# A change to a kernel

A Trainium2 kernel in Tile for eight cores. Each change is traced through the code before it is run; then its result is given, and at the end why.

## The inputs

From the reference program:

~~~python
D_MODEL = 1024
BATCH = 1
SEQ = 1024
DEPTH = 2
N_META = 16
HEAD_DIM = 64
A_Q_HEADS = D_MODEL // HEAD_DIM
A_KV_HEADS = A_Q_HEADS // 4
IDX_HEADS = 8
IDX_DIM = 64
B_HEADS = D_MODEL // HEAD_DIM
D_FF = 4 * D_MODEL
BLOCK = 128
TOPK_MAX = 256
ROPE_THETA = 10000.0
EPS = 1e-6
N_A = DEPTH // 2
N_B = DEPTH - N_A
A_Q_W = A_Q_HEADS * HEAD_DIM
A_KV_W = A_KV_HEADS * HEAD_DIM
IDX_Q_W = IDX_HEADS * IDX_DIM
A_SPLITS = (A_Q_W, A_Q_W + A_KV_W, A_Q_W + 2 * A_KV_W,
            A_Q_W + 2 * A_KV_W + IDX_Q_W, A_Q_W + 2 * A_KV_W + IDX_Q_W + IDX_DIM)
A_IN_W = A_SPLITS[-1] + IDX_HEADS
B_W = B_HEADS * HEAD_DIM
KV_IN_W = 2 * B_W + B_HEADS
kernel_name = "yoco_dsa_fox_hybrid"
_drawn_inputs = setup_float32
def setup_float32(seed: int = 0) -> dict:
    key = jax.random.key(0)
    ks = jax.random.split(key, 18)
    def dense(k, shape, fan_in, scale=1.0):
        return jax.random.normal(k, shape, jnp.float32) * (scale * fan_in ** -0.5)
    def gain(k, shape):
        return 1.0 + 0.02 * jax.random.normal(k, shape, jnp.float32)
    kv_kv = dense(ks[11], (D_MODEL, 2 * B_W), D_MODEL)
    kv_f = dense(ks[17], (D_MODEL, B_HEADS), D_MODEL, 0.25)
    return {
        "x": jax.random.normal(ks[0], (BATCH, SEQ, D_MODEL), jnp.float32),
        "meta_tokens": jax.random.normal(ks[1], (N_META, D_MODEL), jnp.float32),
        "attn_norm": gain(ks[2], (DEPTH, D_MODEL)),
        "mlp_norm": gain(ks[3], (DEPTH, D_MODEL)),
        "mlp_w1": dense(ks[4], (DEPTH, D_MODEL, D_FF), D_MODEL),
        "mlp_w2": dense(ks[5], (DEPTH, D_FF, D_MODEL), D_FF),
        "a_w_in": dense(ks[6], (N_A, D_MODEL, A_IN_W), D_MODEL),
        "a_q_gain": gain(ks[7], (N_A, HEAD_DIM)),
        "a_k_gain": gain(ks[8], (N_A, HEAD_DIM)),
        "a_w_out": dense(ks[9], (N_A, A_Q_W, D_MODEL), A_Q_W),
        "kv_norm": gain(ks[10], (D_MODEL,)),
        "kv_w": jnp.concatenate([kv_kv, kv_f], axis=1),
        "kv_f_bias": jax.random.uniform(ks[12], (B_HEADS,), jnp.float32, 1.0, 4.0),
        "kv_k_gain": gain(ks[13], (HEAD_DIM,)),
        "b_w_q": dense(ks[14], (N_B, D_MODEL, B_W), D_MODEL),
        "b_q_gain": gain(ks[15], (N_B, HEAD_DIM)),
        "b_w_out": dense(ks[16], (N_B, B_W, D_MODEL), B_W),
    }
def setup_float32(seed=0):
    import zlib
    import numpy as np
    out = dict(_drawn_inputs(seed))
    spreads = {}
    factors = {'attn_norm': 3.578,
     'a_q_gain': 8.0,
     'a_k_gain': 8.0,
     'kv_norm': 8.0,
     'kv_k_gain': 8.0,
     'b_q_gain': 8.0}
    for name, (base, spread) in spreads.items():
        noise = np.random.default_rng([zlib.crc32(name.encode()), seed]).standard_normal(out[name].shape)
        drawn = base * np.exp(spread * noise) if base else spread * noise
        out[name] = __import__('jax').numpy.asarray(drawn.astype(out[name].dtype))
    for name, factor in factors.items():
        out[name] = (out[name] * factor).astype(out[name].dtype)
    return out
def setup_inputs():
    return {k: jnp.asarray(v).astype(jnp.bfloat16) for k, v in setup_float32(0).items()}
~~~

## The kernel

This version passes the check below. Parts that the changes do not touch are left out, as marked.

~~~python
from contextlib import ExitStack
import numpy as np
from concourse import mybir
import concourse.bass as bass
F16 = mybir.dt.float16
BF = mybir.dt.bfloat16
F32 = mybir.dt.float32
ALU = mybir.AluOpType
ACT = mybir.ActivationFunctionType
AX = mybir.AxisListType
G8 = [list(range(8))]
DBG = None
# ... lines 13 to 17 left out
def _tables():
# ... lines 19 to 42 left out
    blk = np.kron(np.eye(2), np.ones((64, 64))).astype(np.float32) / 64.0
# ... lines 44 to 46 left out
def kernel(tc, ins, outs):
    nc = tc.nc
    V, S, PL, PE = nc.vector, nc.scalar, nc.gpsimd, nc.tensor
# ... lines 50 to 53 left out
    eye_d = nc.inline_tensor(np.eye(128, dtype=np.float32))
# ... lines 55 to 60 left out
    with ExitStack() as ctx:
# ... lines 62 to 67 left out
        def wload(dst, src, after=None):
            i = nc.sync.dma_start(out=dst, in_=src)
            if len(wchain) >= 2:
                dep(i, wchain[-2], "pace")
            if after is not None:
                dep(i, after, "gate")
            wchain.append(i)
            return i
        def wtile(pool="a"):
            return wpools[pool].tile([128, 4096], BF, name="w", tag="w")
# ... lines 78 to 82 left out
        eye = eyet[:]
        nc.scalar.dma_start(out=eye, in_=eye_d[:, :])
# ... lines 85 to 89 left out
        wI = wtile()
        wIv = wI[:].rearrange("p (c n) -> p c n", c=8)
        wrows = win[0].rearrange("(c p) n -> p c n", p=128)
        nc.sync.dma_start(out=wkiwi[:], in_=wrows[:, :, 2048:2120])
# ... lines 94 to 98 left out
        for hh in range(2):
            nc.sync.dma_start(out=wIv[:, :, 256 * hh : 256 * hh + 256], in_=wrows[:, :, 1536 + 256 * hh : 1792 + 256 * hh])
# ... lines 101 to 103 left out
        for i, ap in enumerate((ins["a_q_gain"][0:1, :], ins["a_k_gain"][0:1, :], ins["b_q_gain"][0:1, :], ins["kv_k_gain"].rearrange("(o d) -> o d", o=1))):
            nc.gpsimd.dma_start(out=grow[24 + i : 25 + i, :].rearrange("o (e d) -> o e d", e=2), in_=ap.unsqueeze(1).to_broadcast([1, 2, 64]))
        nc.gpsimd.dma_start(out=grow[0:16, :], in_=ins["mlp_norm"].rearrange("l (c p) -> (l c) p", p=128))
        nc.gpsimd.dma_start(out=grow[16:24, :], in_=ins["kv_norm"].rearrange("(c p) -> c p", p=128))
# ... lines 108 to 113 stand in the diff
        def load_w1(l, b, pool="a", after=None):
            t = wtile(pool)
            v = t[:].rearrange("p (c n) -> p c n", c=8)
            wload(v, ins["mlp_w1"][l].rearrange("(c p) n -> p c n", p=128)[:, :, 512 * b : 512 * b + 512], after)
            return v
        def load_w2(l, b, pool="a", after=None):
            t = wtile(pool)
# ... lines 121 to 126 stand in the diff
        V.memset(onesb[:], 1.0)
        onesf = pp.tile([128, 128], F32, name="onesf")
        V.memset(onesf[:], 1.0)
# ... lines 130 to 140 left out
        hT = pp.tile([128, 8, 130], F32, name="hT")
        xT = pp.tile([128, 8, 130], BF, name="xT")
        iot = pp.tile([128, 1040], F32, name="iot")
        def rsqrt_act(dst, src, n, scale=1.0, bias=None):
            S.activation(dst, src, ACT.Ln, scale=scale, bias=epst[:n, :] if bias is None else bias)
            S.activation(dst, dst, ACT.Exp, scale=-0.5)
        with tc.sbuf_pool(name="L0", bufs=1) as p0:
# ... lines 148 to 150 left out
            qhi = p0.tile([128, 16, 130], F16, name="qhi")
            q2 = p0.tile([68, 16, 130], F16, name="q2")
            B = p0.tile([128, 1040], BF, name="B")
            vmall = p0.tile([16, 256], F16, name="vmall")
            with tc.sbuf_pool(name="L0i", bufs=1) as pi, tc.psum_pool(name="psA", bufs=2) as ps:
                kiall = pi.tile([128, 8, 260], F16, name="kiall")
                kall = pi.tile([128, 8, 520], F16, name="kall")
                vall = pi.tile([128, 8, 256], F16, name="vall")
                with tc.collective(replica_groups=G8, shared_outs=[kiall[:], kall[:], vall[:], vmall[:]], sems=4) as cc:
                    wps = ps.tile([128, 512], F32, name="wps", tag="sm")
# ... lines 161 to 168 left out
                    gps = ps.tile([128, 16], BF, name="gps", tag="sm")
                    PE.transpose(gps[:], growA[:], eyeb[0:16, 0:16])
                    V.tensor_copy(gA[:], gps[:])
                    xps = ps.tile([128, 8, 128], BF, name="xps", tag="sm")
                    for c in range(8):
                        PE.transpose(xps[:, c, :], xn[:, c * 128 : (c + 1) * 128], eyeb[:])
                    xmps = ps.tile([128, 8, 2], BF, name="xmps", tag="sm")
# ... lines 176 to 179 left out
                    S.copy(xT[:, 4:8, 0:128], xps[:, 4:8, :])
                    xhl = pi.tile([128, 2, 8, 130], BF, name="xhl")
                    for c in range(8):
                        S.activation(xhl[:, 0, c, :], xT[:, c, :], ACT.Copy, scale=gA[:, c : c + 1])
                        V.scalar_tensor_tensor(xhl[:, 1, c, :], xT[:, c, :], gA[:, c : c + 1], xhl[:, 0, c, :], ALU.mult, ALU.subtract)
                    vr = pi.tile([128, 2, 2], F32, name="vr")
                    V.tensor_scalar(vr[:, 0, :], s2[:], 1.0 / 1024.0, EPS, ALU.mult, ALU.add)
                    S.activation(vr[:, 1, :], vr[:, 0, :], ACT.Ln)
                    S.activation(vr[:, 1, :], vr[:, 1, :], ACT.Exp, scale=-0.5)
# ... lines 189 to 191 left out
                    V.tensor_scalar(nt[:], nt[:], -0.5, 1.5, ALU.mult, ALU.add)
# ... lines 193 to 195 left out
                    for w_ in range(2):
                        V.tensor_scalar(dgv[:, w_, 0:128], eye, vr[:, w_, 0:1], None, ALU.mult)
                        V.tensor_scalar(dgv[0:2, w_, 128:130], eyet[0:2, 0:2], vr[0:2, w_, 1:2], None, ALU.mult)
                    vps = ps.tile([128, 2, 130], F32, name="vps", tag="sm")
# ... lines 200 to 203 left out
                    def proj(dst, w, col0, ncol, n):
                        for c in range(8):
                            for hl in range(2):
                                PE.matmul(dst, lhsT=w[:, c, col0 : col0 + ncol], rhs=xhl[:, hl, c, 0:n], start=c == 0 and hl == 0, stop=c == 7 and hl == 1)
                    kips = ps.tile([64, 130], F32, name="kips", tag="sm")
# ... lines 209 to 211 left out
                    kirot = ps.tile([64, 130], F32, name="kirot", tag="sm")
# ... lines 213 to 216 left out
                    V.tensor_tensor(kib[:], kirot[:], cst[0:64, 1, :], ALU.mult)
                    V.tensor_tensor(kia[:], kia[:], kib[:], ALU.add)
                    kicat = pi.tile([128, 2, 130], F16, name="kicat")
# ... lines 220 to 226 stand in the diff
                    for c in range(8):
                        for hl in range(2):
                            PE.matmul(wips[:], lhsT=xhl[:, hl, c, 0:128], rhs=wkiwi[:, c, 64:72], start=c == 0 and hl == 0, stop=c == 7 and hl == 1)
                    aw = pi.tile([128, 8], F32, name="aw")
# ... lines 231 to 236 stand in the diff
                        qips = ps.tile([128, 128], F32, name="qips", tag="sm")
                        proj(qips[:], wIv, 128 * j, 128, 128)
                        qi32 = pi.tile([128, 128], F32, name="qi32", bufs=2)
                        S.copy(qi32[:], qips[:])
                        qirot = ps.tile([128, 128], F32, name="qirot", tag="sm")
# ... lines 242 to 244 left out
                        qib = pi.tile([128, 128], F32, name="qib", bufs=2)
                        V.tensor_tensor(qib[:], qirot[:], cst[:, 1, 0:128], ALU.mult)
                        V.tensor_tensor(qia[:], qia[:], qib[:], ALU.add)
# ... lines 248 to 279 stand in the diff
                    for b in range(2):
                        wload(wO[b][:].rearrange("p (c n) -> p c n", c=4), ins["a_w_out"][0].rearrange("(c p) n -> p c n", p=128)[:, 4 * b : 4 * b + 4, :])
                    w1 = [load_w1(0, b) for b in range(8)]
                    w2 = []
                    gps2 = ps.tile([128, 28], BF, name="gps2", tag="sm")
                    PE.transpose(gps2[:], grow[:], eyeb[0:28, 0:28])
                    S.copy(gB[:], gps2[:])
                    PL.iota(iot[:], [[1, 1040]], base=0, channel_multiplier=0, allow_small_or_imprecise_dtypes=True)
                    PL.memset(vaug[:], 1.0)
                    PL.tensor_scalar(eyeeps[:], eye, EPS, 1.0, ALU.mult, ALU.mult)
                    def qk(j0, nch, w, g, tag):
                        raw = pi.tile([128, 4, 130], F32, name="raw" + tag, tag="raw", bufs=2)
                        sqt = pi.tile([128, 4, 130], F32, name="sqt" + tag, tag="sqt", bufs=1)
                        scl = pi.tile([128, 4, 130], F32, name="scl" + tag, tag="scl", bufs=2)
                        for a in range(0, nch, 2):
                            qps = ps.tile([128, 2, 130], F32, name="qps", tag="sm")
                            for j in range(j0 + a, j0 + a + 2):
                                proj(qps[:, j - j0 - a, :], w[j // 4], 128 * (j % 4), 128, 130)
                            S.activation(sqt[:, a : a + 2, :], qps[:], ACT.Square)
                            S.activation(raw[:, a : a + 2, :], qps[:], ACT.Copy, scale=g)
                            st = ps.tile([128, 2, 130], F32, name="nst", tag="sm")
                            PE.matmul(st[:], lhsT=blk, rhs=sqt[:, a : a + 2, :], start=True, stop=False)
                            PE.matmul(st[:], lhsT=eyeeps[:], rhs=vbc.unsqueeze(1).to_broadcast([128, 2, 130]), start=False, stop=True)
                            S.activation(scl[:, a : a + 2, :], st[:], ACT.Ln)
                            S.activation(scl[:, a : a + 2, :], scl[:, a : a + 2, :], ACT.Exp, scale=-0.5)
                            PL.tensor_tensor(raw[:, a : a + 2, :], raw[:, a : a + 2, :], scl[:, a : a + 2, :], ALU.mult)
                            rt = ps.tile([128, 2, 130], F32, name="nrt", tag="sm")
                            PE.matmul(rt[:], lhsT=perm, rhs=raw[:, a : a + 2, :], start=True, stop=True)
                            S.copy(scl[:, a : a + 2, :], rt[:])
                            PL.tensor_tensor(raw[:, a : a + 2, :], raw[:, a : a + 2, :], cst[:, 0:1, :].to_broadcast([128, 2, 130]), ALU.mult)
                            PL.tensor_tensor(scl[:, a : a + 2, :], scl[:, a : a + 2, :], cst[:, 1:2, :].to_broadcast([128, 2, 130]), ALU.mult)
                            PL.tensor_tensor(raw[:, a : a + 2, :], raw[:, a : a + 2, :], scl[:, a : a + 2, :], ALU.add)
                        return raw[:, 0:nch, :]
                    g8 = pi.tile([128, 1], F32, name="g8")
                    S.activation(g8[:], gB[:, 24:25], ACT.Copy, scale=0.125)
                    kr = qk(0, 2, [wKVv], gB[:, 25:26], "k")
                    kcat = pi.tile([128, 4, 130], F16, name="kcat")
                    for e in range(2):
                        PL.tensor_copy(kcat[0:64, e::2, :], kr[64 * e : 64 * e + 64, :, :])
                        V.tensor_tensor(kcat[64:128, e::2, :], kr[64 * e : 64 * e + 64, :, :], kcat[0:64, e::2, :], ALU.subtract)
                    inc = cc.remote_dma_broadcast_einops(kall[:], kcat[:].rearrange("p g t -> p (g t)"), remote_sem=cc.sems[1], repeat="R p f -> S p R f")
# ... lines 321 to 323 left out
                    for (dst, a, b, n, col) in ((vs, 0, 128, 128, 0), (vms, 128, 130, 2, 1)):
                        vp = ps.tile([128, 256], F32, name="vp", tag="sm")
                        for c in range(8):
                            for hl in range(2):
                                PE.matmul(vp[0:n, :], lhsT=xhl[:, hl, c, a:b], rhs=wKVv[:, c, 256:512], start=c == 0 and hl == 0, stop=c == 7 and hl == 1)
                        S.activation(dst[:], vp[0:n, :], ACT.Copy, scale=vr[0:n, 1, col : col + 1])
                    inc = cc.remote_dma_broadcast_einops(vall[:], vs[:], remote_sem=cc.sems[2], repeat="R (k i) f -> S (R i) k f", sizes=dict(k=8, i=16))
# ... lines 331 to 344 stand in the diff
                V.tensor_reduce(lo[:], acc, AX.X, ALU.min)
                sc = pi.tile([128, 1048], F32, name="sc")
                V.memset(sc[:, 1040:1048], 3e30)
                mx = pi.tile([128, 1], F32, name="mx")
                V.tensor_tensor_reduce(out=sc[:, 0:1040], in0=acc, in1=cb[:], scale=1.0, scalar=-3e38, op0=ALU.add, op1=ALU.max, accum_out=mx[:])
                w0 = pi.tile([128, 1], F32, name="w0")
                V.tensor_tensor(w0[:], mx[:], lo[:], ALU.subtract)
                V.tensor_scalar(w0[:], w0[:], 1.0001, 1e-20, ALU.mult, ALU.add)
                wst = pi.tile([128, NIT, 2], F32, name="wst")
                wk1 = pi.tile([128, NIT, 2], F32, name="wk1")
                for it in range(NIT):
                    f = 3.0 ** -(it + 1)
                    PL.memset(wst[:, it, 0:1], f)
                    PL.memset(wst[:, it, 1:2], 2 * f)
                    PL.memset(wk1[:, it, :], f)
# ... lines 360 to 362 left out
                V.tensor_scalar(tt[:], wst[:, 0, :], lo[:], None, ALU.add)
                jA = pi.tile([128, 1040], BF, name="jA", tag="jk", bufs=2)
                jB = pi.tile([128, 1040], BF, name="jB", tag="jk", bufs=2)
                for it in range(NIT):
                    cnt = pi.tile([128, 2], F32, name="cnt", tag="cnt", bufs=2)
                    V.tensor_scalar(jA[:], sc[:, 0:1040], tt[:, 0:1], -256.0, ALU.is_lt, ALU.add, accum_out=cnt[:, 0:1])
                    S.activation(jB[:], sc[:, 0:1040], ACT.Sign, scale=-1.0, bias=tt[:, 1:2], accum_out=cnt[:, 1:2])
# ... lines 370 to 372 left out
                    if it + 1 < NIT:
                        tt = pi.tile([128, 2], F32, name="tt", tag="tt", bufs=2)
                        V.tensor_scalar(tt[:], wst[:, it + 1, :], step[:], lo[:], ALU.add, ALU.add)
                    lo2 = pi.tile([128, 1], F32, name="lo2", tag="lo2", bufs=2)
                    V.tensor_tensor(lo2[:], lo[:], step[:], ALU.add)
                    lo = lo2
                hi = pi.tile([128, 1], F32, name="hi")
                V.tensor_scalar(hi[:], lo[:], wk1[:, NIT - 1, 0:1], rwt[:, 2:3], ALU.add, ALU.min)
                m1 = pi.tile([128, 1040], BF, name="m1")
                chi = pi.tile([128, 1], F32, name="chi")
                V.tensor_scalar(m1[:], sc[:, 0:1040], hi[:], 0.0, ALU.is_ge, ALU.add, accum_out=chi[:])
                mw = pi.tile([128, 1040], BF, name="mw", tag="jk", bufs=2)
                PL.tensor_scalar(mw[:], m1[:], -NEG, NEG, ALU.mult, ALU.add)
                V.scalar_tensor_tensor(sc[:, 0:1040], m1[:], -2e30, sc[:, 0:1040], ALU.mult, ALU.add)
# ... lines 387 to 389 left out
                V.tensor_scalar(r8[:], chi[:], -1.0, 256.0, ALU.mult, ALU.add)
                V.tensor_tensor(r8[:], r8[:], rwt[:, 1:2], ALU.min)
                g8v = pi.tile([128, 8], F32, name="g8v")
                V.tensor_scalar(g8v[:], iot[:, 0:8], r8[:], 6e30, ALU.is_ge, ALU.mult)
                V.scalar_tensor_tensor(v8[:], g8v[:], -3e30, v8[:], ALU.add, ALU.max)
# ... lines 395 to 400 stand in the diff
                PL.tensor_copy(vaug[0:16, 0, :, 0:64], vmall[:].rearrange("p (g d) -> p g d", g=4))
                S.copy(eyeh[:], eye)
                S.activation(neyeb[:], eye, ACT.Copy, scale=-1.0)
                S.copy(blkb[:], blk)
                S.copy(fb[:], fbb[:])
# ... lines 406 to 408 left out
            with tc.sbuf_pool(name="L0a", bufs=2) as pa, tc.psum_pool(name="psB", bufs=2) as ps:
                k2 = pa.tile([68, 4, 1040], F16, name="k2", bufs=1)
                V.memset(k2[64:68, :, :], 64.0)
                for g in range(4):
                    S.copy(k2[0:64, g, :], kT[0:64, g, :])
                eye4 = pa.tile([128, 4, 128], BF, name="eye4", bufs=1)
                V.tensor_copy(eye4[:], eyeb[:].unsqueeze(1).to_broadcast([128, 4, 128]))
                junk = pa.tile([128, 1024], BF, name="junk", bufs=1)
                def max_pass(g):
                    m4 = pa.tile([128, 4], F32, name="m4")
                    msp = ps.tile([128, 4, 16], F32, name="msp", tag="st", bufs=6)
                    for hh in range(4):
                        PE.matmul(msp[:, hh, :], lhsT=qhi[:, 4 * g + hh, 0:128], rhs=kT[:, g, 0:16], start=True, stop=True)
                    mt = pa.tile([128, 4, 16], F32, name="mt")
                    V.tensor_tensor(mt[:], msp[:], B[:, 0:16].unsqueeze(1).to_broadcast([128, 4, 16]), ALU.add)
                    mt2 = pa.tile([128, 4], F32, name="mt2")
                    V.tensor_reduce(mt2[:], mt[:], AX.X, ALU.max)
                    for hh in range(4):
                        for a in range(2):
                            sp = ps.tile([128, 512], F32, name="sp", tag="st", bufs=6)
# ... lines 429 to 434 stand in the diff
                    V.tensor_scalar(mh[:], mb[:], -1.0 / 64.0, None, ALU.mult)
                    mtp = ps.tile([4, 128], F16, name="mtp", tag="st", bufs=6)
                    PE.transpose(mtp[:], mh[:], eyeh[:])
                    V.tensor_tensor(q2[64:68, 4 * g : 4 * g + 4, 0:128], mtp[:].unsqueeze(1).to_broadcast([4, 4, 128]), eyet[0:4, 0:4].unsqueeze(2).to_broadcast([4, 4, 128]), ALU.mult)
                def attend(g):
                    pv = ps.tile([128, 4, 128], F32, name="pv", tag="pv", bufs=2)
                    for ch in range(9):
                        j = ch - 1
                        c0 = 0 if ch == 0 else 16 + 128 * j
                        nk = 16 if ch == 0 else 128
                        q0 = 0 if ch == 0 else 16 * j
                        st = ps.tile([128, 4, 128], F32, name="st", tag="st", bufs=6)
                        sv = st[0:nk, :, q0:128]
                        PE.matmul(sv, lhsT=kT[:, g, c0 : c0 + nk], rhs=qhi[:, 4 * g : 4 * g + 4, q0:128], start=True, stop=False)
                        PE.matmul(sv, lhsT=B[:, c0 : c0 + nk], rhs=eye4[:, :, q0:128], start=False, stop=False)
                        PE.matmul(sv, lhsT=k2[:, g, c0 : c0 + nk], rhs=q2[:, 4 * g : 4 * g + 4, q0:128], start=False, stop=True)
# ... lines 451 to 456 stand in the diff
                    for e in range(2):
                        V.tensor_tensor(oT[64 * e : 64 * e + 64, 2 * g : 2 * g + 2, 0:128], pv[0:64, e::2, :], rl4[:, e::2, :], ALU.mult)
                def meta_queries():
                    mm = pa.tile([8, 16], F32, name="mm")
                    V.tensor_scalar(mm[:], iot[0:8, 0:16], rwt[0:8, 3:4], NEG, ALU.is_gt, ALU.mult)
                    qmh = pa.tile([128, 32], F16, name="qmh")
                    V.tensor_copy(qmh[:].rearrange("p (h t) -> p h t", t=2), qhi[:, :, 128:130])
                    qml = pa.tile([64, 32], F16, name="qml")
                    V.tensor_copy(qml[:].rearrange("p (h t) -> p h t", t=2), q2[0:64, :, 128:130])
# ... lines 466 to 469 left out
                    sm = pa.tile([8, 4, 16], F32, name="sm")
                    V.tensor_tensor(sm[:], psm[:], mm[:].unsqueeze(1).to_broadcast([8, 4, 16]), ALU.add)
                    mxm = pa.tile([8, 4], F32, name="mxm")
                    V.tensor_reduce(mxm[:], sm[:], AX.X, ALU.max)
                    V.tensor_tensor(sm[:], sm[:], mxm[:].unsqueeze(2).to_broadcast([8, 4, 16]), ALU.subtract)
                    S.activation(sm[:], sm[:], ACT.Exp)
                    V.tensor_reduce(mxm[:], sm[:], AX.X, ALU.add)
                    V.reciprocal(mxm[:], mxm[:])
                    pmn = pa.tile([8, 4, 16], F16, name="pmn")
                    V.tensor_tensor(pmn[:], sm[:], mxm[:].unsqueeze(2).to_broadcast([8, 4, 16]), ALU.mult)
# ... lines 480 to 484 left out
                    pvm = ps.tile([64, 4, 4, 2], F32, name="pvm", tag="st", bufs=6)
                    for g in range(4):
# ... lines 487 to 501 stand in the diff
                    op = ps.tile([128, 2, 130], F32, name="op", tag="st", bufs=6)
                    for dd in range(2):
                        for c in range(8):
                            PE.matmul(op[:, dd, :], lhsT=wO[c // 4][:].rearrange("p (c n) -> p c n", c=4)[:, c % 4, 128 * (a + dd) : 128 * (a + dd) + 128], rhs=oT[:, c, :], start=c == 0, stop=c == 7)
                    V.tensor_tensor(hT[:, a : a + 2, :], op[:], xT[:, a : a + 2, :], ALU.add)
        if DBG:
            DBG(tc, "hT0", hT[:])
        def rstd_bc(pool, ps, n, tag):
            sqb = pool.tile([128, 8, 130], BF, name="sqb" + tag)
            vp = ps.tile([128, 130], F32, name="vp" + tag, tag="mm")
            for a in range(0, 8, 2):
                S.activation(sqb[:, a : a + 2, 0:n], hT[:, a : a + 2, 0:n], ACT.Square)
# ... lines 514 to 518 left out
        def mlp_up(pool, ps, l, n, w1):
            r = rstd_bc(pool, ps, n, "m%d" % l)
            nT = pool.tile([128, 8, 130], F16, name="nT")
            for c in range(8):
                V.scalar_tensor_tensor(nT[:, c, 0:n], hT[:, c, 0:n], gB[:, 8 * l + c : 8 * l + c + 1], r[:, 0:n], ALU.mult, ALU.mult)
            zT = pool.tile([128, 32, 130], BF, name="zT")
            for f0 in range(0, 32, 2):
                zp = ps.tile([128, 2, 130], F32, name="zp", tag="mm")
# ... lines 527 to 530 left out
                S.activation(zr[:, :, 0:n], zp[:, :, 0:n], ACT.Relu)
# ... lines 532 to 534 left out
        def load_cols(src):
            r_ = []
            for b in range(2):
                t = wtile()
                tv = t[:].rearrange("p (c n) -> p c n", c=8)
                wload(tv, src[:, :, 512 * b : 512 * b + 512])
                r_.append(tv)
            return r_
        wK1 = load_cols(kvr)
        wQ1 = load_cols(ins["b_w_q"][0].rearrange("(c p) n -> p c n", p=128))
        wV1 = load_cols(kvr[:, :, 1024:2048])
        wO1 = [wtile(), wtile()]
        for b in range(2):
            wload(wO1[b][:].rearrange("p (c n) -> p c n", c=4), ins["b_w_out"][0].rearrange("(c p) n -> p c n", p=128)[:, 4 * b : 4 * b + 4, :])
        with tc.sbuf_pool(name="M0", bufs=1) as pm, tc.psum_pool(name="psC", bufs=4) as ps:
            zT = mlp_up(pm, ps, 0, 130, w1)
            for a in range(0, 8, 2):
                yp = ps.tile([128, 2, 130], F32, name="yp", tag="mm")
                for dd in range(2):
                    for f in range(32):
                        PE.matmul(yp[:, dd, :], lhsT=w2[f // 4][:, f % 4, 128 * (a + dd) : 128 * (a + dd) + 128], rhs=zT[:, f, :], start=f == 0, stop=f == 31)
                V.tensor_tensor(hT[:, a : a + 2, :], yp[:], hT[:, a : a + 2, :], ALU.add)
        if DBG:
            DBG(tc, "hT1", hT[:])
        with tc.sbuf_pool(name="L1", bufs=1) as p1:
# ... lines 560 to 578 left out
            with tc.collective(replica_groups=G8, shared_outs=[kall[:], qall[:], vall[:], lall[:], oall[:]], sems=5) as cc:
                with tc.sbuf_pool(name="L1a", bufs=1) as pa, tc.psum_pool(name="psD", bufs=3) as ps:
# ... lines 581 to 614 left out
                    V.tensor_scalar(fz[:], fp[:], fb[:], 0.0, ALU.add, ALU.min)
                    V.tensor_tensor(ab[:], ab[:], fz[:], ALU.subtract)
                    V.tensor_scalar(ab[:], ab[:], 1.0 / 16.0, None, ALU.mult)
                    inc = cc.remote_dma_broadcast_einops(lall[:], ab[:], remote_sem=cc.sems[3], repeat="R p f -> S p R f")
                    cc.wait_inc(cc.sems[3], inc, acquire=[lall[:]])
                    inc = cc.remote_dma_broadcast_einops(kall[:], ksend[:], remote_sem=cc.sems[0], rearrange="R p S f -> S p R f")
# ... lines 621 to 623 left out
                    inc = cc.remote_dma_broadcast_einops(qall[:], qsend[:], remote_sem=cc.sems[1], rearrange="R p S f -> S p R f")
                    cc.wait_inc(cc.sems[1], inc, acquire=[qall[:]])
                    vsend = pa.tile([128, 8, 130], F16, name="vsend")
                    for grp in ((0, 1, 2), (3, 4, 5), (6, 7)):
                        m_ = len(grp)
                        kp = ps.tile([128, 3, 130], F32, name="vp1", tag="mm")
                        for jj, j in enumerate(grp):
                            projT(kp[:, jj, :], wV1, j, uk, 130)
                        S.copy(vsend[:, grp[0] : grp[0] + m_, :], kp[:, 0:m_, :])
                    inc = cc.remote_dma_broadcast_einops(vall[:], vsend[:], remote_sem=cc.sems[2], rearrange="R p S f -> S p R f")
                    cc.wait_inc(cc.sems[2], inc, acquire=[vall[:]])
                    def order(dst, src, meta=True):
                        if meta:
                            i_ = V.tensor_copy(dst[:, 16:1040].rearrange("p (k R i) -> p k R i", k=8, R=8), src[:, :, 0:128].rearrange("p R (k i) -> p k R i", k=8))
                            V.tensor_copy(dst[:, 0:16].rearrange("p (R i) -> p R i", R=8), src[:, :, 128:130])
                            return i_
                        else:
                            V.tensor_copy(dst.rearrange("p (k R i) -> p k R i", k=8, R=8), src.rearrange("p R (k i) -> p k R i", k=8))
# ... lines 642 to 644 left out
                    V.tensor_tensor_scan(c16[:], one16[:], lft[:], 0.0, ALU.mult, ALU.add)
                    c48 = pa.tile([48, 1040], F16, name="c48")
                    PL.memset(c48[:], 0.0)
                    V.tensor_copy(c48[0:16, :], c16[:])
                    V.tensor_tensor(c48[32:48, :], c16[:], c48[0:16, :], ALU.subtract)
                    order(kt[:], kall[:])
                    order(qt[:], qall[:], False)
                    for e in range(2):
                        for (a, b) in ((0, 512), (512, 1024), (1024, 1040)):
                            cp = ps.tile([128, 512], F32, name="cp1", tag="mm")
                            PE.matmul(cp[:, 0 : b - a], lhsT=sel48[:, e : e + 1].to_broadcast([48, 128]), rhs=c48[:, a:b], start=True, stop=True)
                            S.copy(cbt[:, e, a:b], cp[:, 0 : b - a])
# ... lines 657 to 668 left out
                    for e in range(2):
                        S.copy(va1[:, 1:9, e, 64 * e : 64 * e + 64], vtp[:, :, 64 * e : 64 * e + 64])
# ... lines 671 to 676 left out
                    if DBG:
                        DBG(tc, "qt", qt[:]); DBG(tc, "kt", kt[:]); DBG(tc, "va1", va1[:]); DBG(tc, "cbt", cbt[:])
                with tc.sbuf_pool(name="L1b", bufs=2) as pa, tc.psum_pool(name="psE", bufs=2) as ps:
# ... lines 680 to 686 stand in the diff
                        for kk in range(4):
                            k = 4 * hf + kk
                            for e in range(2):
                                PE.matmul(msp[e][:, kk, :], lhsT=qt[hs[e], 128 * k : 128 * k + 128], rhs=kt[hs[e], 0:16], start=True, stop=True)
                        for e in range(2):
                            mt = pa.tile([128, 4, 16], F32, name="mt1")
                            V.tensor_tensor(mt[:], msp[e][:], cbt[:, e : e + 1, 0:16].to_broadcast([128, 4, 16]), ALU.add)
                            V.tensor_reduce(mr[e][:], mt[:], AX.X, ALU.max)
                        for kk in range(4):
                            k = 4 * hf + kk
                            n = 128 * (k + 1)
                            for a in range(0, n, 512):
# ... lines 699 to 703 left out
                                    for e in range(2):
                                        PE.matmul(sp[e][:, 128 * k - a : n - a], lhsT=eyeb[:], rhs=maskb[:, 1, :], start=False, stop=True)
                                for e in range(2):
# ... lines 707 to 719 stand in the diff
                            nk = 16 if ch == 0 else 128
                            c0 = 0 if ch == 0 else 128 * ch - 112
                            q0 = max(0, 128 * (ch - 1) - 512 * hf)
                            dia = ch > 4 * hf
                            st = [ps.tile([128, 512], F32, name="st%d" % e, tag="st", bufs=6) for e in range(2)]
                            for e in range(2):
                                PE.matmul(st[e][0:nk, q0:512], lhsT=kt[hs[e], c0 : c0 + nk], rhs=qt[hs[e], 512 * hf + q0 : 512 * hf + 512], start=True, stop=False)
                            for e in range(2):
                                dgv = dgs[2 * hf + e][:].rearrange("p k q -> p (k q)")
                                PE.matmul(st[e][0:nk, q0:512], lhsT=onesb[:, 0:nk], rhs=dgv[:, q0:512], start=False, stop=not dia)
                                if dia:
                                    PE.matmul(st[e][0:nk, q0 : q0 + 128], lhsT=eyeb[:], rhs=maskb[:, 0, :], start=False, stop=True)
                            for e in range(2):
# ... lines 733 to 744 stand in the diff
                        DBG(tc, "oall", oall[:])
            with tc.psum_pool(name="psF", bufs=2) as ps:
                for a in range(0, 8, 4):
                    op = ps.tile([128, 4, 128], F32, name="op1", tag="mm")
                    for dd in range(4):
                        for c in range(8):
                            PE.matmul(op[:, dd, :], lhsT=wO1[c // 4][:].rearrange("p (c n) -> p c n", c=4)[:, c % 4, 128 * (a + dd) : 128 * (a + dd) + 128], rhs=oall[:, c, :], start=c == 0, stop=c == 7)
                    g_o = V.tensor_tensor(hT[:, a : a + 4, 0:128], op[:], hT[:, a : a + 4, 0:128], ALU.add)
                    if a == 0:
                        w2b += [load_w2(1, b, "a", g_o) for b in range(5, 8)]
        with tc.sbuf_pool(name="M1", bufs=1) as pm, tc.psum_pool(name="psG", bufs=3) as ps:
            pieces = ((0, 512), (512, 768), (768, 1024))
# ... lines 757 to 768 stand in the diff
                    S.copy(ys[:, 0 : b - a], yp[:, 0 : b - a])
                    inc = cc.remote_dma_broadcast_einops(yv[pi_], ys[:, 0 : b - a], remote_sem=cc.sems[pi_], repeat="R p f -> S p R f")
                    cc.wait_inc(cc.sems[pi_], inc, acquire=[yv[pi_]])
                    for k in range(8):
                        (nc.sync if k % 2 else nc.scalar).dma_start(out=ov[k, :, :, a:b], in_=yv[pi_][16 * k : 16 * k + 16])
~~~

## The check

Each version is built for the chip and then run in the instruction-level simulator with its race detector on. The run must end, and the outputs must be finite and agree with the reference within bounds. A version can fail by a data race, a semaphore race, a deadlock, NaN or inf, wrong values, a read of memory that it has not written, or a refusal by the build. The simulator fills memory that was never written with NaN and refuses most reads of bytes that still belong to an earlier tile. Tile gives a tile its slot at its first write; tiles of one tag take their slots in the order in which the code first writes them, while other ready work may be reordered; a deadlock over slots is found when the kernel is built.

## Change 1, to the kernel above

~~~diff
--- before.py
+++ after.py
@@ -108,6 +108,9 @@
         wKV = wtile()
         wKVv = wKV[:].rearrange("p (c n) -> p c n", c=8)
         wload(wKVv, wrows[:, :, 1024:1536])
+        wQ = [wtile(), wtile()]
+        for b in range(2):
+            wload(wQ[b][:].rearrange("p (c n) -> p c n", c=8), wrows[:, :, 512 * b : 512 * b + 512])
         kvr = ins["kv_w"].rearrange("(c p) n -> p c n", p=128)
         wf = pp.tile([128, 8, 16], BF, name="wf")
         fbb = pp.tile([16, 1], BF, name="fbb")
@@ -121,6 +124,10 @@
             v = t[:].rearrange("p (f n) -> p f n", f=4)
             wload(v, ins["mlp_w2"][l].rearrange("(f p) n -> p f n", p=128)[:, 4 * b : 4 * b + 4, :], after)
             return v
+        def run(*gens):
+            gens = list(gens)
+            while gens:
+                gens = [g_ for g_ in gens if next(g_, 0) is None]
         eyeb = pp.tile([128, 128], BF, name="eyeb")
         V.tensor_copy(eyeb[:], eye)
         onesb = pp.tile([128, 512], BF, name="onesb")
@@ -220,7 +227,7 @@
                     V.tensor_copy(kicat[0:64, 0, :], kia[:])
                     S.copy(kicat[64:128, 0, :], kia[:])
                     V.tensor_tensor(kicat[0:64, 1, :], kia[:], kicat[0:64, 0, :], ALU.subtract)
-                    g_ki = V.tensor_copy(kicat[64:128, 1, :], kicat[0:64, 1, :])
+                    V.tensor_copy(kicat[64:128, 1, :], kicat[0:64, 1, :])
                     inc = cc.remote_dma_broadcast_einops(kiall[:], kicat[:].rearrange("p a f -> p (a f)"), remote_sem=cc.sems[0], repeat="R p f -> S p R f")
                     cc.wait_inc(cc.sems[0], inc, acquire=[kiall[:]])
                     wips = ps.tile([128, 8], F32, name="wips", tag="sm")
@@ -231,6 +238,8 @@
                     S.activation(aw[:], wips[:], ACT.Abs)
                     sg = pi.tile([128, 8], F32, name="sg")
                     S.activation(sg[:], wips[:], ACT.Sign)
+                    wis = pi.tile([128, 8], F32, name="wis")
+                    S.copy(wis[:], wips[:])
                     qih = pi.tile([128, 4, 128], F16, name="qih")
                     qil = pi.tile([128, 4, 128], F16, name="qil")
                     for j in range(4):
@@ -248,32 +257,41 @@
                         S.copy(qih[:, j, :], qia[:])
                         V.tensor_tensor(qil[:, j, :], qia[:], qih[:, j, :], ALU.subtract)
                     def reorder(eng, dst, src, a):
-                        eng.tensor_copy(dst[:, 16:1040].rearrange("p (k R i) -> p k R i", k=8, R=8), src[:, :, a : a + 128].rearrange("p R (k i) -> p k R i", k=8))
+                        i_ = eng.tensor_copy(dst[:, 16:1040].rearrange("p (k R i) -> p k R i", k=8, R=8), src[:, :, a : a + 128].rearrange("p R (k i) -> p k R i", k=8))
                         eng.tensor_copy(dst[:, 0:16].rearrange("p (R i) -> p R i", R=8), src[:, :, a + 128 : a + 130])
+                        return i_
                     kih = pi.tile([128, 1040], F16, name="kih")
                     kil = pi.tile([128, 1040], F16, name="kil")
-                    reorder(V, kih, kiall, 0)
+                    g_ki = reorder(V, kih, kiall, 0)
                     reorder(V, kil, kiall, 130)
                     accw = pi.tile([128, 1048], F32, name="accw")
                     acc = accw[:, 0:1040]
+                    terms = ((qih, kih), (qih, kil), (qil, kih))
+                    lpm = ps.tile([128, 8, 16], F32, name="lpm", tag="sm")
                     for j in range(4):
-                        lp = [ps.tile([128, 1536], F32, name="lp%d" % e, tag="big") for e in range(2)]
-                        for a, b in ((0, 512), (512, 1024), (1024, 1040)):
-                            for i_, (qq, kk) in enumerate(((qih, kih), (qih, kil), (qil, kih))):
+                        for i_, (qq, kk) in enumerate(terms):
+                            for e in range(2):
+                                PE.matmul(lpm[:, 2 * j + e, :], lhsT=qq[64 * e : 64 * e + 64, j, :], rhs=kk[64 * e : 64 * e + 64, 0:16], start=i_ == 0 and e == 0, stop=i_ == 2, skip_group_check=True)
+                    for j in range(4):
+                        lp = [ps.tile([128, 1024], F32, name="lp%d" % e, tag="big", bufs=3) for e in range(2)]
+                        for a in (0, 512):
+                            for i_, (qq, kk) in enumerate(terms):
                                 for e in range(2):
-                                    PE.matmul(lp[e][:, a:b], lhsT=qq[64 * e : 64 * e + 64, j, :], rhs=kk[64 * e : 64 * e + 64, a:b], start=i_ == 0, stop=i_ == 2)
+                                    PE.matmul(lp[e][:, a : a + 512], lhsT=qq[64 * e : 64 * e + 64, j, :], rhs=kk[64 * e : 64 * e + 64, 16 + a : 528 + a], start=i_ == 0, stop=i_ == 2)
                         for e in range(2):
                             h = 2 * j + e
-                            rl = pi.tile([128, 1040], F32, name="rl", tag="t4", bufs=2)
-                            S.activation(rl[:], lp[e][:, 0:1040], ACT.Relu, scale=aw[:, h : h + 1])
+                            rl = pi.tile([128, 1024], F32, name="rl", tag="t4", bufs=2)
+                            S.activation(rl[:], lp[e][:], ACT.Relu, scale=aw[:, h : h + 1])
                             if h == 0:
-                                V.tensor_scalar(acc, rl[:], sg[:, 0:1], None, ALU.mult)
+                                V.tensor_scalar(acc[:, 16:1040], rl[:], sg[:, 0:1], None, ALU.mult)
                             else:
-                                V.scalar_tensor_tensor(acc, rl[:], sg[:, h : h + 1], acc, ALU.mult, ALU.add)
-                    wQ = [wtile(), wtile()]
-                    for b in range(2):
-                        wload(wQ[b][:].rearrange("p (c n) -> p c n", c=8), wrows[:, :, 512 * b : 512 * b + 512], g_ki)
-                    wload(wf[:], kvr[:, :, 2048:2064])
+                                V.scalar_tensor_tensor(acc[:, 16:1040], rl[:], sg[:, h : h + 1], acc[:, 16:1040], ALU.mult, ALU.add)
+                        if j == 0:
+                            lr = pi.tile([128, 8, 16], F32, name="lr")
+                            V.tensor_scalar(lr[:], lpm[:], 0.0, None, ALU.max)
+                            V.tensor_tensor(lr[:], lr[:], wis[:].unsqueeze(2).to_broadcast([128, 8, 16]), ALU.mult)
+                            V.tensor_reduce(acc[:, 0:16], lr[:].rearrange("p h k -> p k h"), AX.X, ALU.add)
+                    wload(wf[:], kvr[:, :, 2048:2064], g_ki)
                     wload(fbb[:], ins["kv_f_bias"].rearrange("(h o) -> h o", o=1))
                     wload(mats[:, 2:4, :], mats_d[:, 2:4, :])
                     wO = [wtile(), wtile()]
@@ -331,14 +349,6 @@
                     cc.wait_inc(cc.sems[2], inc, acquire=[vall[:]])
                     inc = cc.remote_dma_broadcast_einops(vmall[:], vms[:], remote_sem=cc.sems[3], repeat="R p f -> S (R p) f")
                     cc.wait_inc(cc.sems[3], inc, acquire=[vmall[:]])
-                wQv = [w_[:].rearrange("p (c n) -> p c n", c=8) for w_ in wQ]
-                for j0 in (0, 4):
-                    qr = qk(j0, 4, wQv, g8[:], "q")
-                    for e in range(2):
-                        qs = slice(2 * j0 + e, 2 * j0 + 8, 2)
-                        S.copy(qhi[0:64, qs, :], qr[64 * e : 64 * e + 64, :, :])
-                        PL.tensor_copy(qhi[64:128, qs, :], qr[64 * e : 64 * e + 64, :, :])
-                        PL.tensor_tensor(q2[0:64, qs, :], qr[64 * e : 64 * e + 64, :, :], qhi[64 * e : 64 * e + 64, qs, :], ALU.subtract)
                 cb = pi.tile([128, 1040], BF, name="cb")
                 V.tensor_scalar(cb[:], iot[:], rwt[:, 0:1], -1e30, ALU.is_gt, ALU.mult)
                 lo = pi.tile([128, 1], F32, name="lo")
@@ -395,6 +405,14 @@
                 s3 = accw
                 V.match_replace(s3[:], v8[:], sc[:], 9e30)
                 V.scalar_tensor_tensor(B[:], s3[:, 0:1040], 5e30, mw[:], ALU.is_lt, ALU.mult)
+                wQv = [w_[:].rearrange("p (c n) -> p c n", c=8) for w_ in wQ]
+                for j0 in (0, 4):
+                    qr = qk(j0, 4, wQv, g8[:], "q")
+                    for e in range(2):
+                        qs = slice(2 * j0 + e, 2 * j0 + 8, 2)
+                        S.copy(qhi[0:64, qs, :], qr[64 * e : 64 * e + 64, :, :])
+                        PL.tensor_copy(qhi[64:128, qs, :], qr[64 * e : 64 * e + 64, :, :])
+                        PL.tensor_tensor(q2[0:64, qs, :], qr[64 * e : 64 * e + 64, :, :], qhi[64 * e : 64 * e + 64, qs, :], ALU.subtract)
                 for g in range(4):
                     reorder(PL, kT[:, g, :], kall, 130 * g)
                 PL.tensor_copy(vaug[:, 1:9, :, 0:64], vall[:].rearrange("p k (g d) -> p k g d", g=4))
@@ -429,6 +447,7 @@
                             PE.matmul(sp[:], lhsT=qhi[:, 4 * g + hh, 0:128], rhs=kT[:, g, 16 + 512 * a : 528 + 512 * a], start=True, stop=True)
                             prev = mt2 if a == 0 else m4
                             V.tensor_tensor_reduce(out=junk[:, 0:512], in0=sp[:], in1=B[:, 16 + 512 * a : 528 + 512 * a], scale=1.0, scalar=prev[:, hh : hh + 1], op0=ALU.add, op1=ALU.max, accum_out=m4[:, hh : hh + 1])
+                            yield
                     mb = pa.tile([128, 4], BF, name="mb")
                     V.tensor_copy(mb[:], m4[:])
                     mh = pa.tile([128, 4], F16, name="mh")
@@ -451,6 +470,7 @@
                         pt = pa.tile([128, 4, 128], BF, name="pt", bufs=4)
                         S.activation(pt[0:nk, :, q0:128], sv, ACT.Exp)
                         PE.matmul(pv[:, :, q0:128], lhsT=vaug[0:nk, ch, g, :], rhs=pt[0:nk, :, q0:128], start=ch == 0, stop=ch == 8)
+                        yield
                     rl4 = pa.tile([64, 4, 128], F32, name="rl4")
                     S.activation(rl4[:], pv[64:128, :, :], ACT.Ln)
                     S.activation(rl4[:], rl4[:], ACT.Exp, scale=-1.0)
@@ -487,15 +507,12 @@
                         PE.matmul(pvm[:, g, :, :], lhsT=vmall[:, 64 * g : 64 * g + 64], rhs=pmts[:, g, :], start=True, stop=True)
                     for e in range(2):
                         V.tensor_copy(oT[64 * e : 64 * e + 64, :, 128:130].rearrange("p (g b) t -> p g b t", g=4), pvm[:, :, e::2, :])
-                max_pass(0)
-                max_pass(1)
-                attend(0)
-                max_pass(2)
-                attend(1)
+                run(max_pass(0))
+                run(max_pass(1), attend(0))
                 meta_queries()
-                max_pass(3)
-                attend(2)
-                attend(3)
+                run(max_pass(2), attend(1))
+                run(max_pass(3), attend(2))
+                run(attend(3))
                 if DBG:
                     DBG(tc, "oT", oT[:]); DBG(tc, "kT", kT[:]); DBG(tc, "qhi", qhi[:]); DBG(tc, "B", B[:])
                 for a in range(0, 8, 2):
@@ -680,7 +697,7 @@
                     osend = pa.tile([128, 8, 128], F16, name="osend", bufs=1)
                     hs = [slice(0, 64), slice(64, 128)]
                     dgs = []
-                    for hf in range(2):
+                    def maxes(hf):
                         mo = [pa.tile([128, 4], F32, name="mo%d" % e) for e in range(2)]
                         mr = [pa.tile([128, 4], F32, name="mr%d" % e) for e in range(2)]
                         msp = [ps.tile([128, 4, 16], F32, name="msp%d" % e, tag="st", bufs=6) for e in range(2)]
@@ -707,13 +724,14 @@
                                     prev = mr[e] if a == 0 else mo[e]
                                     junk = pa.tile([128, 512], BF, name="junk1")
                                     V.tensor_tensor_reduce(out=junk[:, 0 : b - a], in0=sp[e][:, 0 : b - a], in1=cbt[:, e, 16 + a : 16 + b], scale=1.0, scalar=prev[:, kk : kk + 1], op0=ALU.add, op1=ALU.max, accum_out=mo[e][:, kk : kk + 1])
+                                yield
                         for e in range(2):
                             mb = pa.tile([128, 4], BF, name="mb1")
                             V.tensor_copy(mb[:], mo[e][:])
                             dg = pa.tile([128, 4, 128], BF, name="dg%d" % e)
                             V.tensor_tensor(dg[:], neyeb[:].unsqueeze(1).to_broadcast([128, 4, 128]), mb[:].unsqueeze(2).to_broadcast([128, 4, 128]), ALU.mult)
                             dgs.append(dg)
-                    for hf in range(2):
+                    def attn(hf):
                         pv = [ps.tile([128, 512], F32, name="pv%d" % e, tag="pv") for e in range(2)]
                         last = 4 * hf + 4
                         for ch in range(last + 1):
@@ -733,12 +751,16 @@
                                 pt = pa.tile([128, 512], BF, name="pt1", bufs=4)
                                 S.activation(pt[0:nk, q0:512], st[e][0:nk, q0:512], ACT.Exp, bias=nck[0:nk, ch, e : e + 1])
                                 PE.matmul(pv[e][:, q0:512], lhsT=va1[0:nk, ch, e, :], rhs=pt[0:nk, q0:512], start=ch == 0, stop=ch == last)
+                            yield
                         for e in range(2):
                             rl1 = pa.tile([128, 512], F32, name="rl1")
                             od, ld = hs[e], hs[1 - e]
                             S.activation(rl1[od, :], pv[e][ld, :], ACT.Ln)
                             S.activation(rl1[od, :], rl1[od, :], ACT.Exp, scale=-1.0)
                             V.tensor_tensor(osend[od, :, 64 * hf : 64 * hf + 64].rearrange("p S (k i) -> p k S i", k=4), pv[e][od, :].rearrange("p (k S i) -> p k S i", k=4, S=8), rl1[od, :].rearrange("p (k S i) -> p k S i", k=4, S=8), ALU.mult)
+                    run(maxes(0))
+                    run(maxes(1), attn(0))
+                    run(attn(1))
                     inc = cc.remote_dma_broadcast_einops(oall[:], osend[:], remote_sem=cc.sems[4], rearrange="R p S f -> S p R f")
                     cc.wait_inc(cc.sems[4], inc, acquire=[oall[:]])
                     if DBG:
@@ -757,12 +779,16 @@
             yall = pm.tile([128, 8192], BF, name="yall")
             yv = [yall[:, 8 * a : 8 * b].rearrange("p (R n) -> p R n", R=8) for (a, b) in pieces]
             with tc.collective(replica_groups=G8, shared_outs=[yall[:]], sems=len(pieces)) as cc:
+                yps = []
+                for (a, b) in pieces:
+                    yp = ps.tile([128, 512], F32, name="yp1", tag="y", bufs=3)
+                    for dd in range(a // 128, b // 128):
+                        PE.matmul(yp[:, 128 * dd - a : 128 * dd - a + 128], lhsT=hT[:, dd, 0:128], rhs=eye, start=dd == a // 128, stop=False)
+                    yps.append(yp)
                 zT = mlp_up(pm, ps, 1, 128, w1b)
                 ov = out[0].rearrange("(k r i) d -> k i r d", k=8, r=8)
                 for pi_, (a, b) in enumerate(pieces):
-                    yp = ps.tile([128, 512], F32, name="yp1", tag="mm")
-                    for dd in range(a // 128, b // 128):
-                        PE.matmul(yp[:, 128 * dd - a : 128 * dd - a + 128], lhsT=hT[:, dd, 0:128], rhs=eye, start=dd == a // 128, stop=False)
+                    yp = yps[pi_]
                     for f in range(32):
                         PE.matmul(yp[:, 0 : b - a], lhsT=zT[:, f, 0:128], rhs=w2b[f // 4][:, f % 4, a:b], start=False, stop=f == 31)
                     ys = pm.tile([128, 512], BF, name="ys", bufs=2)
~~~

### Trace

1. Hunks in order.
   - wQ: two `wtile()` tiles and their loads move to the top, right after wKV.
   - `run` is added, a round-robin over generators.
   - `g_ki` now names the first copy of `reorder(V, kih, kiall, 0)`.
   - `wis`, [128,8] F32, is a copy of `wips`.
   - Indexer: the 16 meta columns go to `lpm`, [128,8,16] F32, tag "sm". `lp` shrinks from 1536 to 1024 columns, tag "big", bufs 2 to 3. `acc` is written in two parts.
   - The q projection moves behind the threshold search.
   - `max_pass`, `attend`, `maxes` and `attn` become generators, run in pairs. `meta_queries` moves earlier.
   - M1: the residual matmuls go first, into three "y" banks.

2. wQ: can a slot or a name fail? `wrows` is defined above the new lines, and wQ is first written after wKV and before wO, the same tag order as before. Its readers, `qk(j0, 4, wQv, ...)`, now come later, so the slots are held longer. The pool's bufs and the w2 loads are left out. In the printed lines, nothing that `qk` reads is loaded behind wQ's slot: gB comes from `grow`, `vr` and `xhl` from x. No cycle shows.

3. `g_ki`: it is assigned at the kih reorder and read at `wload(wf[:], ..., g_ki)`, later in the code. That copy needs kiall, which `cc.wait_inc(cc.sems[0], inc, acquire=[kiall[:]])` supplies. The wf load waits for it and nothing before it needs wf. The edge points forward.

4. PSUM space in psA: "sm" has 2 slots of one bank. "big" was 2 slots of 3 banks and is now 3 slots of 2 banks, since 1024 × 4 = 4096 bytes. The total is 8 both times. Does holding `lpm` in one "sm" slot starve anything? Its reader `V.tensor_scalar(lr[:], lpm[:], ...)` comes at j = 0, and no "sm" tile is created in between. The next is `gps2`. Space and slots agree.

5. `lp` columns: a = 0 reads keys 16:528 into lp 0:512; a = 512 reads 528:1040 into 512:1024. Each is one full bank, with its own start at i_ = 0. `rl` [128,1024] goes to `acc[:, 16:1040]`, also 1024 wide. As before, e = 0 and e = 1 write different tiles, `lp[0]` and `lp[1]`.

6. `lpm` accumulation bits, by hand. At j = 0, i_ = 0, e = 0, start is true: the bank's bits are cleared and columns 0:16 are written. At e = 1, start is false and columns 16:32 have clear bits, so they are overwritten. At i_ = 1 and 2 both blocks add. At j = 1 the start clears the bits again, but not the data of the closed blocks. At j = 3 columns 96:112 and 112:128 behave likewise. If the matmuls land one after another, the sums are right.

7. Do they land one after another? The operands are `lhsT=qq[64 * e : 64 * e + 64, j, :]` and `rhs=kk[64 * e : 64 * e + 64, 0:16]`. For e = 0, K covers partitions 0–63, which is row tile 0. For e = 1 it is 64–127, row tile 64. The output of both is `lpm[:, 2 * j + e, :]`: all 128 partitions of one 2 KiB bank (8 × 16 × 4 = 512 bytes). The e loop is innermost, so the 24 matmuls alternate row tiles 0, 64, 0, 64 and so on, 16 columns each.

8. What orders neighbours of that stream? They are all on TensorE, so Tile gives them queue order and no wait. The Trainium skill's TensorE page says matmuls in distinct row groups run concurrently, starting about 4 ns apart. Completion in program order does not keep their writes apart in time. The skill's PSUM page says different row tiles cannot access one PSUM bank at the same time and that software must synchronise them. It gives a measured PSUM_COLLISION for two row tiles in one bank × quadrant from 4 fp32 columns per matmul. Here there are 16. Disjoint columns do not help, since the conflict is by bank and quadrant.

9. Does another line separate them? `skip_group_check=True` concerns group checking and adds no wait. No full-height matmul stands between e = 0 and e = 1. Elsewhere the printed code gives each 64-row half its own tile: `lp[e]`, and `msp[e]`, `sp[e]` and `st[e]` in L1. The conflict stands, from the first pair at j = 0.

10. Meta scores otherwise: the old form is sg·relu(|w|·l), the new one is relu(l)·w through `wis`; these are equal. `lr` reads one PSUM input; `tensor_reduce` over "p k h" gives [128,16] in `acc[:, 0:16]`. All 1040 columns of `acc` are written before `V.tensor_reduce(lo[:], acc, ...)`.

11. The moved q block still stands inside the scope of pi and psA. Its writes to qhi and q2[0:64] precede `max_pass`. The tags raw, sqt and scl follow the k call in order, with kr's readers already issued.

12. `run`: a `yield` returns None and keeps the generator; exhaustion returns 0 and drops it. max_pass(1) yields 8 times, attend(0) 9. `q2[64:68, ...]` for g = 0 is written at the end of `run(max_pass(0))`, before attend(0). Each later pair runs max_pass(g+1) beside attend(g). PSUM is 6 "st" plus 2 "pv" banks, and across a yield only `pv` is kept. `meta_queries` reads qhi, q2[0:64] and vmall, and nothing from attend.

13. L1: maxes(0) appends dgs[0] and dgs[1], maxes(1) appends dgs[2] and dgs[3]. attn(0) starts after the first pair and attn(1) after the second. The two `pv` tiles of attn(0) are read before attn(1) takes them. Indices and slots fit.

14. M1: "mm" has 3 banks and "y" 3, six in the printed lines. For each piece the first `dd` starts, later `dd` blocks overwrite clear bits, and the w2 matmuls with start=False add to them. `mlp_up` works in other banks and reads hT without writing it. The sums agree.

15. Weighing: the rest of the change holds in the printed lines. The one fault is `lpm`: matmuls of row tiles 0 and 64 write one bank with no order except the queue, on every schedule that keeps the code's order. The forecast is a PSUM bank conflict there. The doubt is whether the check models concurrent row tiles; if it does not, the values come out right and the version would pass.

Verdict before the run: it fails with a data race (chance of passing: 21 in 100).

### Result

The version failed with a data race.

~~~text
concourse.bass_interp.WorkerRaceCondition: Worker process crashed during simulation: 1 (exit code 1), 2 (exit code 1), 3 (exit code 1), 4 (exit code 1), 5 (exit code 1), 7 (exit code 1), 8 (exit code 1)
Worker 1 raised bass_rust.PsumBankConflict: PSUM bank conflict (core 0): PE WRITE(lpm_442) and the earlier PE WRITE(lpm_442) both use PSUM bank 0, partitions 0-31, and nothing orders them: the earlier instruction is PE instruction #256 and engine PE is only synchronized with PE instructions through #252. PSUM collision: two Tensor Engine matmuls from different row tiles (stationary operands at SBUF partitions 0 and 64, tiling mode 64x128) write the same PSUM bank quadrant (partitions 0-127 and 0-127) without ordering. The PE array runs different row tiles of one tiling mode concurrently; on tr [cut]
Prior Instruction I-443 :  PE Matmult wait:S[DVE_88]>=56 out=[dt.float32@lpm_442_set:[[128, 128], [1, 16]]] in=[dt.float16@kih_435_set:[[1040, 64], [1, 16]], dt.float16@qih_321_set:[[512, 64], [1, 128]]] start_tensor_calc=True stop_tensor_calc=False tile_size=(64, 128) tile_position=(0, 0) ldweights=False  layer=timed_kernel
Current Instruction I-444 :  PE Matmult out=[dt.float32@lpm_442_set+16:[[128, 128], [1, 16]]] in=[dt.float16@kih_435_set+66560:[[1040, 64], [1, 16]], dt.float16@qih_321_set+32768:[[512, 64], [1, 128]]] start_tensor_calc=False stop_tensor_calc=False tile_size=(64, 128) tile_position=(64, 0) ldweights=False  layer=timed_kernel
Prior Instruction Traceback:
File "kernel.py", line 274, in kernel
PE.matmul(lpm[:, 2 * j + e, :], lhsT=qq[64 * e : 64 * e + 64, j, :], rhs=kk[64 * e : 64 * e + 64, 0:16], start=i_ == 0 and e == 0, stop=i_ == 2, skip_group_check=True)
E
~~~

## Trying a fix

Steps 7 and 8 found this fault. I-443 is the e = 0 matmul (partition 0), I-444 the e = 1 matmul (partition 64); both write `lpm_442` in bank 0, and PE is synchronized only through #252 while the earlier write is #256. Each e needs its own bank.

~~~diff
--- before.py
+++ after.py
@@ -268,9 +268,9 @@
                     acc = accw[:, 0:1040]
                     terms = ((qih, kih), (qih, kil), (qil, kih))
-                    lpm = ps.tile([128, 8, 16], F32, name="lpm", tag="sm")
+                    lpm = [ps.tile([128, 4, 16], F32, name="lpm%d" % e, tag="sm") for e in range(2)]
                     for j in range(4):
                         for i_, (qq, kk) in enumerate(terms):
                             for e in range(2):
-                                PE.matmul(lpm[:, 2 * j + e, :], lhsT=qq[64 * e : 64 * e + 64, j, :], rhs=kk[64 * e : 64 * e + 64, 0:16], start=i_ == 0 and e == 0, stop=i_ == 2, skip_group_check=True)
+                                PE.matmul(lpm[e][:, j, :], lhsT=qq[64 * e : 64 * e + 64, j, :], rhs=kk[64 * e : 64 * e + 64, 0:16], start=i_ == 0, stop=i_ == 2)
                     for j in range(4):
                         lp = [ps.tile([128, 1024], F32, name="lp%d" % e, tag="big", bufs=3) for e in range(2)]
@@ -289,5 +289,6 @@
                         if j == 0:
                             lr = pi.tile([128, 8, 16], F32, name="lr")
-                            V.tensor_scalar(lr[:], lpm[:], 0.0, None, ALU.max)
+                            for e in range(2):
+                                V.tensor_scalar(lr[:, e::2, :], lpm[e][:], 0.0, None, ALU.max)
                             V.tensor_tensor(lr[:], lr[:], wis[:].unsqueeze(2).to_broadcast([128, 8, 16]), ALU.mult)
                             V.tensor_reduce(acc[:, 0:16], lr[:].rearrange("p h k -> p k h"), AX.X, ALU.add)
~~~

Each bank now receives one row tile only, and `lr[:, e::2, :]` keeps head 2j + e. The two tiles fill both "sm" slots; their readers need no further "sm" tile, and `gps2` comes later, so no cycle shows and PSUM stays at 8 banks. Each start clears bits while closed blocks keep their data. The remaining risk is a fault in the later, never simulated parts: the generators, the moved q block or M1. Chance of passing: 85 in 100.

The patched version passed the check.

The run confirms the cause: with one tile per row tile the check passes, though the patched version was not run on a chip. The patch cures the fault by separating the banks and adds no wait between the two streams. It holds both "sm" slots, where one was free, until the `lr` reads. No run tested alone the new `start` or the dropped `skip_group_check=True`. No other printed line of the change shares a tile this way.

## Why change 1 failed

The deciding rule is in the Trainium skill's PSUM page: two row tiles may not write one PSUM bank at the same time, and software has to order them or keep them in separate banks.

Before the change the meta columns were part of `lp[e]`, one tile for each row tile, so the two never shared a bank.

The fault is real on the chip too: that page reports error 1004, measured at 4 or more columns per matmul.

The trace in hindsight. The forecast was right. Steps 7 and 8 decided it, and the result confirms the first pair at j = 0.

Step 15's doubt, "whether the check models concurrent row tiles", is settled: it does. Step 2 rested on left-out lines, the pool's bufs and the w2 loads; the patched version keeps that order and passes, which settles it for the build.

To carry over. When a change packs several small matmul outputs into one PSUM bank quadrant, check the start partitions of the stationary operands: if they lie in different row tiles of one tiling mode, give each row tile a PSUM tile of its own or order their writes with a wait or an explicit drain, since disjoint columns and queue order do not keep the writes apart.
